# A change to a kernel

A Trainium2 kernel in raw Bass. Each change is traced through the code before it is run; then its result is given, and at the end why.

## The inputs

From the reference program:

~~~python
D_MODEL = 1024
BATCH = 1
SEQ = 512
DEPTH = 1
CHUNK = 64
POOL_WINDOWS = (2, 4, 8, 16)
POOL_GROUPS = len(POOL_WINDOWS)
D_POOL = D_MODEL // 2
POOL_GC = D_POOL // POOL_GROUPS
RWKV_HEAD = 64
D_RWKV = D_MODEL
RWKV_HEADS = D_RWKV // RWKV_HEAD
D_DECAY_LORA = 64
D_AAA_LORA = 64
D_GATE_LORA = 160
D_FF = 4 * D_MODEL
N_BRANCH = 2
D_SHIFTED = 3 * D_RWKV + D_DECAY_LORA + D_AAA_LORA + D_GATE_LORA
D_IN = D_POOL + D_SHIFTED + N_BRANCH * D_MODEL
SHIFT_SPLITS = (D_RWKV, 2 * D_RWKV, 3 * D_RWKV, 3 * D_RWKV + D_DECAY_LORA,
                3 * D_RWKV + D_DECAY_LORA + D_AAA_LORA)
ALPHA = (2 * DEPTH) ** 0.25
BETA = (8 * DEPTH) ** -0.25
LN_EPS = 1e-5
GN_EPS = 64e-5
kernel_name = "hybrid_pool_rwkv7_adaln_deepnorm"
_drawn_inputs = setup_inputs
def setup_inputs(seed: int = 0) -> dict:
    key = jax.random.key(seed)
    ks = jax.random.split(key, 28)
    L = DEPTH
    def nrm(k, shape, scale):
        return jax.random.normal(k, shape, jnp.float32) * scale
    return {
        "x": nrm(ks[0], (BATCH, SEQ, D_MODEL), 1.0),
        "c": nrm(ks[1], (BATCH, D_MODEL), 1.0),
        "w_ada": nrm(ks[2], (L, D_MODEL, 6 * D_MODEL), 0.5 * D_MODEL ** -0.5),
        "b_ada": nrm(ks[3], (L, 6 * D_MODEL), 0.02),
        "w_in": nrm(ks[4], (L, D_MODEL, D_IN), D_MODEL ** -0.5),
        "mu_shift": jax.random.uniform(ks[5], (L, D_SHIFTED), jnp.float32),
        "pool_mix": nrm(ks[6], (L, POOL_GROUPS, POOL_GC, POOL_GC), POOL_GC ** -0.5),
        "pool_scale": 1.0 + nrm(ks[7], (L, D_POOL), 0.1),
        "w_pool_up": nrm(ks[8], (L, D_POOL, D_MODEL), D_POOL ** -0.5),
        "w0": jax.random.uniform(ks[9], (L, D_RWKV), jnp.float32, -4.0, 1.0),
        "w_decay_up": nrm(ks[10], (L, D_DECAY_LORA, D_RWKV), 0.5 * D_DECAY_LORA ** -0.5),
        "a0": nrm(ks[11], (L, D_RWKV), 0.5),
        "w_aaa_up": nrm(ks[12], (L, D_AAA_LORA, D_RWKV), 0.5 * D_AAA_LORA ** -0.5),
        "w_gate_up": nrm(ks[13], (L, D_GATE_LORA, D_RWKV), D_GATE_LORA ** -0.5),
        "k_k": 0.85 + nrm(ks[14], (L, D_RWKV), 0.05),
        "k_a": 1.0 + nrm(ks[15], (L, D_RWKV), 0.05),
        "r_k": nrm(ks[16], (L, RWKV_HEADS, RWKV_HEAD), 0.1),
        "gn_g": 1.0 + nrm(ks[17], (L, D_RWKV), 0.05),
        "gn_b": nrm(ks[18], (L, D_RWKV), 0.02),
        "w_rwkv_up": nrm(ks[19], (L, D_RWKV, D_MODEL), D_RWKV ** -0.5),
        "w_out": nrm(ks[20], (L, D_MODEL, D_MODEL), BETA * D_MODEL ** -0.5),
        "ln1_g": 1.0 + nrm(ks[21], (L, D_MODEL), 0.05),
        "ln1_b": nrm(ks[22], (L, D_MODEL), 0.02),
        "w_ff1": nrm(ks[23], (L, D_MODEL, D_FF), D_MODEL ** -0.5),
        "w_ff2": nrm(ks[24], (L, D_FF, D_MODEL), BETA * D_FF ** -0.5),
        "ln2_g": 1.0 + nrm(ks[25], (L, D_MODEL), 0.05),
        "ln2_b": nrm(ks[26], (L, D_MODEL), 0.02),
    }
def setup_inputs(seed=0):
    import zlib
    import numpy as np
    out = dict(_drawn_inputs(seed))
    spreads = {}
    factors = {'w_decay_up': 5.059,
     'k_k': 8.0,
     'k_a': 5.424,
     'gn_g': 7.825,
     'gn_b': 28.394,
     'ln1_b': 2.713,
     'ln2_b': 2.806,
     'pool_scale': 3.348}
    for name, (base, spread) in spreads.items():
        noise = np.random.default_rng([zlib.crc32(name.encode()), seed]).standard_normal(out[name].shape)
        drawn = base * np.exp(spread * noise) if base else spread * noise
        out[name] = __import__('jax').numpy.asarray(drawn.astype(out[name].dtype))
    for name, factor in factors.items():
        out[name] = (out[name] * factor).astype(out[name].dtype)
    return out
~~~

## The kernel

This version passes the check below. Parts that the changes do not touch are left out, as marked.

~~~python
import itertools
from contextlib import ExitStack
import concourse.bass as bass
from concourse import mybir
P = 128
ALU = mybir.AluOpType
ACT = mybir.ActivationFunctionType
AX_X = mybir.AxisListType.X
F32 = mybir.dt.float32
F32R = mybir.dt.float32r
def build(nc, x, c, w_ada, b_ada, w_in, mu_shift, pool_mix, pool_scale, w_pool_up, w0, w_decay_up, a0,
          w_aaa_up, w_gate_up, k_k, k_a, r_k, gn_g, gn_b, w_rwkv_up, w_out, ln1_g, ln1_b, w_ff1, w_ff2,
          ln2_g, ln2_b, out):
    S, D = x.shape[1], x.shape[2]
    KT = D // P
    TB = S // P
# ... lines 17 to 36 left out
    with ctx:
# ... lines 38 to 43 left out
        def sem(name):
            if name not in sems:
                sems[name] = ctx.enter_context(nc.semaphore(name))
            return sems[name]
        to_512 = sb("to_512", [P, 96])
        xrows, res = same_place(("xrows", [P, TB, D], F32), ("res", [P, KT, S], F32))
        xt2, = same_place(("xt2", [P, TB, D], F32))
# ... lines 51 to 54 left out
        RING = 2
        w_raw = [sb(f"w_raw{s}", [P, KT, P]) for s in range(RING)]
        w_hi = [sb(f"w_hi{s}", [P, KT, P], F32R) for s in range(RING)]
        w_lo = [sb(f"w_lo{s}", [P, KT, P], F32R) for s in range(RING)]
        ln_rows, = same_place(("ln_rows", [P, 2, D], F32))
# ... lines 60 to 73 left out
        ident = sb("ident", [P, P])
        ones_all = sb("ones_all", [P, P])
        ones_col = sb("ones_col", [P, 1])
# ... lines 77 to 80 left out
        norms, inverse = sb("norms", [P, 2 * TB]), sb("inverse", [P, 2 * TB])
        params = sb("params", [P, 2 * P])
        derived = sb("derived", [P, 96])
        mod = sb("mod", [P, 48])
        OMM, OMKA, HW0, HA0, CCOL, CS, HKA, NSH = 0, 27, 35, 43, 51, 59, 67, 75
# ... lines 86 to 95 left out
        IB = NT * BPT
        Q = wk.enter_context(nc.sbuf_tensor("Q", [P, IB + 1, C], F32))
        identS = Q[:, IB, :]
        O = quad_tile("O")
        xvb = [quad_tile(f"xvb{s}") for s in range(2)]
        aa_odd = wk.enter_context(nc.sbuf_tensor("aa_odd", [P, S], F32))
# ... lines 102 to 107 stand in the diff
        ptab = stb("ptab", [P, 2, P])
        ada = [stb(f"ada{s}", [P, D]) for s in range(NADA)]
        acc = stb("acc", [P, 2, D])
        h_rest = [stb(f"h_rest{s}", [P, S]) for s in range(4)]
# ... lines 112 to 117 left out
        gate1 = sb("gate1", [P, D])
        w_hi.append(sb("w_hi2", [P, KT, P], F32R))
        w_lo.append(sb("w_lo2", [P, KT, P], F32R))
# ... lines 121 to 125 left out
        w_hi.append(hi3)
        w_lo.append(lo3)
# ... lines 128 to 132 left out
        stat = sb("stat", [P, 2 * TB, 6])
        b_low = [ctx.enter_context(nc.psum_tensor(f"bank{b}", [P, 512], F32)) for b in range(2)]
        pset = [ctx.enter_context(nc.psum_tensor(f"set{s}", [P, 2, 512], F32)) for s in range(3)]
        bank = [b_low[0][:, :], b_low[1][:, :]] + [pset[b // 2][:, b % 2, :] for b in range(6)]
# ... lines 137 to 143 stand in the diff
            return (t2, right_odd)[n % 2][:, :]
        def h2_f32(f):
            return (t2[:, :], t3[:, :], left[:, 0, :], left[:, 1, :])[f % 4]
        def flat(t):
# ... lines 148 to 159 left out
        def by_half(t, rows=slice(0, P)):
            return Q[rows, t * BPT:(t + 1) * BPT, :].rearrange("p (h g c) v -> p g h (c v)", h=2, g=2)
        def one_g(t, g, rows=slice(0, P)):
# ... lines 163 to 181 left out
        PE_ORDER = ["TB", "TK", "O", "BR0", "BR1", "lora0", "mod", "AT0", "AT1", "TV", "AD0", "AD1", "A2T", "norm0", "A4", "A4T",
                    "D1", "KR0", "KR1", "A8T", "D2", "W0", "inv0", "bonus", "D", "lora1", "K", "HD0", "HD1", "yT", "norm1", "gate",
                    "inv1", "V1", "K2", "TT", "AP0", "AP1", "MR0", "MR1", "N", "OI", "S1", "S2", "S3", "S4", "S5", "S6"]
        BY_ACT = ["TB", "TK", "LT0", "LT1", "TV", "A2T", "A4T", "D1", "D2", "W0", "D", "K", "HD0", "HD1", "V1", "TT", "AP0", "N", "OI"]
# ... lines 186 to 188 left out
        def runs(name, it):
            if name in ("O", "mod", "yT", "gate"):
# ... lines 191 to 195 left out
        made_at = {item: at + 1 for at, item in enumerate(pe_items)}
# ... lines 197 to 292 left out
        before, seen = [], {}
# ... lines 294 to 344 left out
        def der(idx, rows=P):
            return derived[0:rows, idx:idx + 1]
        def cut_to(k, tile):
            src = srcs[k]
            return tile[:, :, :] if src is None else tile[:, 0:src.shape[1], 0:src.shape[2]]
        def raw_part(k):
            return cut_to(k, w_raw[raw_of[k]])
        def part_of(k, buf):
            return cut_to(k, buf[slot_of(k)])
        def two_by(tile):
            return tile[:, :, :].rearrange("p k n -> p (k n)").rearrange("p (i f) -> p i f", i=2)
        def load_chunk(sp, k):
            if raw_before[k] is not None:
                sp.wait_ge(sem("lo_ready"), raw_before[k] + 1)
            if raw_of[k] == 7:
                sp.wait_ge(sem("w_used"), K_PU[KT - 1] + 1)
            sp.dma_start(raw_part(k), srcs[k]).then_inc(sem(f"w_in{raw_of[k]}"), 16)
        LAST_FORM = dict(B11="T2", B12="T3", B21="T4", B22="B22")
        def load_out(sp, o):
            z, at = o // 4, o % 4
            if o >= 3:
                sp.wait_ge(sem("lo_ready"), K_OUT + o - 3 + 1)
            src = w_out[0, 2 * P * at:2 * P * (at + 1), z * S:(z + 1) * S].rearrange("(i p) f -> p i f", p=P)
            sp.dma_start(two_by(w_raw[3 + o % 3]), src).then_inc(sem(f"w_in{3 + o % 3}"), 16)
        def load_quarter(sp, u, name):
# ... lines 370 to 376 left out
            else:
                sp.wait_ge(sem("lo_ready"), K_OUT + {"B11": 6, "B12": 7, "B21": 5}[name] + 1)
            src = w_ff2[0, (4 * u + 2 * i) * P:(4 * u + 2 * i + 2) * P, z * S:(z + 1) * S].rearrange("(i p) f -> p i f", p=P)
            sp.dma_start(two_by(w_raw[raw]), src).then_inc(sem(f"w_in{raw}"), 16)
        PRODUCTS = ((0, 4), (2, 0), (5, 4), (4, 6), (1, 4), (6, 6), (3, 4))
        OPENS = (True, True, False, True, False, False, False)
        FREED_BY = (6, None, 0, 5, 2, 3, 4)
        READ_INTO = ((0, 0), (0, 0), (0, 1), (2, 1), (2, 1), (0, 1), (2, 0))
# ... lines 385 to 389 left out
        def lup_next(sp, n):
            for q in range(2):
                if n >= 1:
                    wait_made(sp, f"lora{q}", n - 2)
                cols = slice((2 * n + q) * P, (2 * n + q + 1) * P)
                sp.dma_start(lup[0:DW, q, 0, :], w_decay_up[0, :, cols]).then_inc(sem("lup_in"), 16)
                sp.dma_start(lup[DW:P, q, 0, :], w_aaa_up[0, :, cols]).then_inc(sem("lup_in"), 16)
        def gup_next(sp, n):
            if n >= 1:
                wait_made(sp, "gate", n)
            for q in range(2):
                cols = slice((2 * n + q) * P, (2 * n + q + 1) * P)
# ... lines 402 to 404 left out
        BACK = ((0, 0, 2), (0, 1, 0), (1, 1, 2), (1, 0, 6))
        PLAIN, LAST = (0, 1, 2, 3, 4, 5, 6), (0, 1, 2, 3, 5, 4, 6)
        LOWS_LAST = LAST
        def wait_low(eng, m, unit, units=0):
            if m in LO_BY_DVE and (unit or m > 3):
                eng.wait_ge(sem("lo_by_dve"), units * 5 + (5 * unit + m - 3))
            elif unit == 0 and m < 4:
                eng.wait_ge(sem("lo_ready"), K_FF + m + 1)
            elif m < 4:
                eng.wait_ge(sem("lo_ready"), units * 6 + (K_FF + 4 + 6 * (unit - 1) + 4 + m + 1))
            else:
                eng.wait_ge(sem("lo_ready"), units * 6 + (K_FF + 4 + 6 * unit + m - 7 + 1))
        def loop_link(eng, counts, q, per, step):
            base, seen = {name: counts.get(name, 0) for name in per}, {}
            def link(ins, name=None):
                name = name or step
                seen[name] = seen.get(name, 0) + 1
                ins.then_inc(sem(name), 1)
                eng.wait_ge(sem(name), q * per[name] + (base[name] + seen[name]))
            return link
        def rounds_done(counts, per, rounds):
            for name, n in per.items():
# ... lines 427 to 441 stand in the diff
            gup_next(sp, 0)
            for k in range(RING, K_UP):
                n = (k - 5) // 6
                if k == first_chunk(0):
# ... lines 446 to 476 left out
            for at, src in enumerate((ln2_g, ln2_b)):
                sp.dma_start(ln_rows[:, at, :], src.to_broadcast([P, D])).then_inc(sem("rows_in"), 16)
# ... lines 479 to 489 left out
            sp.wait_ge(sem("stored"), 16 * TB)
        @block.gpsimd
        def _(pool):
            counts = {}
            def link(ins, name=None):
                key = name or "pool_step"
                counts[key] = counts.get(key, 0) + 1
                ins.then_inc(sem(key), 1)
                pool.wait_ge(sem(key), counts[key])
            link(pool.memset(ptab[:, :, :], 0.0), "ptab_zero")
            link(pool.memset(ident[:, :], 0.0))
            link(pool.affine_select(out=ident[:, :], in_=ident[:, :], compare_op=ALU.not_equal, fill=1.0, base=0,
# ... lines 502 to 509 left out
            link(pool.memset(ones_col[:, :], 1.0), "ones_ready")
            for m in (mBR[:, :, :], mAT[:, :, :], mKR[:, :, :], mLT[:, :], ones_head[:, :]):
                link(pool.memset(m, 1.0))
            link(pool.memset(identS, 0.0))
            link(pool.memset(zero_one[:, :, :], 0.0))
            link(pool.memset(ones_pair[:, :], 0.0))
# ... lines 516 to 523 stand in the diff
                keep_where(mBR[half, 1, :], 0, [[1, C]], -1)
                diagonal_blocks(mAT[half, 0, :], 16, C)
                keep_where(mAT[half, 0, :], -1, [[-1, C]], 1)
                keep_where(mLT[half, :], -1, [[16, C // 16], [0, 16]], -1)
                keep_where(mKR[half, 0, :], -1, [[1, C]], -1)
                keep_where(mKR[half, 1, :], 0, [[1, C]], -1)
                for one in (identS[half, :], zero_one[half, 1, :]):
                    link(pool.affine_select(out=one, in_=one, compare_op=ALU.not_equal, fill=1.0, base=0, pattern=[[-1, C]],
                                            channel_multiplier=1))
# ... lines 533 to 542 stand in the diff
            def y_low(m):
                pool.wait_ge(sem("y_hi_ready"), m + 1)
                link(pool.tensor_tensor(y_lo[:, m, :], y[:, m, :], y_hi[:, m, :].bitcast(F32), ALU.subtract), "y_lo_ready")
            def slot(it, s):
                n = it + 1
# ... lines 548 to 563 left out
                if splitting(it, s) is not None:
                    split_lo(splitting(it, s))
# ... lines 566 to 570 left out
            for k in range(K_UP, K_FF + 1):
                split_lo(k)
            pool.wait_ge(sem("last_x_hat"), 1)
            split_lo(K_FF + 1)
            for f in range(1, KT, 2):
                pool.wait_ge(sem("h2_f32"), f + 1)
                pool.wait_ge(sem("h2_hi"), f + 1)
                link(pool.tensor_tensor(h2_lo[:, f, :], h2_f32(f), h2_hi[:, f, :].bitcast(F32), ALU.subtract), "h2_lo_by_pool")
            for k in (K_FF + 2, K_FF + 3):
                split_lo(k)
            def low_part(link, m, unit, units=0):
                pool.wait_ge(sem("hi_ready"), units * PER + (K_FF + PER * unit + m + 1))
                raw = w_raw[CHUNK_RAW[m] if m < 4 else FORM_RAW[FORMS[m - 4]]]
                link(pool.tensor_tensor(w_lo[SLOT[m]][:, :, :], raw[:, :, :], w_hi[SLOT[m]][:, :, :].bitcast(F32), ALU.subtract), "lo_ready")
            def last_sum(link, unit, units=0):
# ... lines 586 to 588 left out
                link(pool.tensor_tensor(t4, t4, w_raw[FORM_RAW["T2"]][:, :, :], ALU.subtract), "summed_late")
# ... lines 590 to 598 left out
            per = {"lo_ready": 6, "summed_late": 1}
# ... lines 600 to 606 left out
            link(pool.tensor_tensor(xt2[:, 0, :], xt2[:, 0, :], ln_rows[:, 1, :], ALU.add), "out_ready0")
        @block.scalar
        def _(act):
            counts = {}
            def link(ins, name=None):
                key = name or "act_step"
                counts[key] = counts.get(key, 0) + 1
                ins.then_inc(sem(key), 1)
                act.wait_ge(sem(key), counts[key])
            def split_hi(k):
# ... lines 617 to 630 left out
                link(act.activation(part_of(k, w_hi), raw_part(k), ACT.Copy), "hi_ready")
                assert counts["hi_ready"] == k + 1
            def shift_first(k, dst, mucol, rows=P):
                act.wait_ge(sem("w_used"), k + 1)
                link(act.activation(dst, in_bank(k)[0:rows, :], ACT.Copy, scale=der(OMM + mucol, rows)), "kept")
            act.dma_start(crow[:, :], c.rearrange("o (r f) -> (o r) f", f=P)).then_inc(sem("c_in"), 16)
            act.wait_ge(sem("c_cols"), 1)
            link(act.activation(derived[:, CS:CS + KT], derived[:, CCOL:CCOL + KT], ACT.Tanh, scale=0.5), "c_tanh")
# ... lines 639 to 644 left out
                    (1, rows2["ln1_b"], prow(ln1_b)), (1, rows2["ln2_g"], prow(ln2_g)), (1, rows2["ln2_b"], prow(ln2_b)),
                    (1, rows2["mu_tail"], mu_shift[:, 26 * P:26 * P + DG1])]
            act.wait_ge(sem("ptab_zero"), 1)
            for tab, at, src in rows:
# ... lines 649 to 656 stand in the diff
                    act.wait_ge(sem("h_lo_ready"), f - 3)
                link(act.activation(h_rest[f % 4][:, :], h_hi[:, f, :].bitcast(F32), ACT.Identity, bias=der(NSH + f)), "h_unshifted")
            for k in (2, 3):
                split_hi(k)
            for k, (dst, mucol, rows) in enumerate(((xwa, 24, P), (xg0, 25, P), (xg1, 26, DG1))):
# ... lines 662 to 667 left out
                else:
                    link(act.activation(dst[0:rows, :], dst[0:rows, :], ACT.Tanh, scale=0.5), "lora_act")
# ... lines 670 to 682 left out
            def squares(it, q):
# ... lines 684 to 689 left out
                link(act.activation((t1[:, :], rk[:, 1, :])[q], xk[:, q, :], ACT.Square, scale=col(rows1["k_k"] + m)), "squared")
            def lora_tanh(it, q):
# ... lines 692 to 698 left out
                link(act.activation(sg[:, :], ps[:, 0, :], ACT.Tanh, bias=der(HW0 + m), scale=0.5), "lora_taken")
                link(act.activation((aa, aa_odd)[q][:, :], ps[:, 1, :], ACT.Tanh, bias=der(HA0 + m), scale=0.5), "lora_taken")
            def norm_root(it, q):
# ... lines 702 to 705 left out
                link(act.activation(norms[:, :], pset[set_of(f"norm{q}")][:, 0, 0:2 * TB], ACT.Sqrt), "norm_taken")
            def decays(it, q):
# ... lines 708 to 714 left out
                link(act.activation(t4[:, q, :], t5[:, :], ACT.Exp, scale=-EXPM))
                link(act.activation(t3[:, :], t5[:, :], ACT.Exp, scale=EXPM), "exps")
            def flip(dst, src, name):
                for p in range(2):
                    for q in range(2):
                        act.dma_start(dst(p, q), src(p, q)).then_inc(sem(name), 16)
# ... lines 721 to 739 left out
            def load_ada(it, kt):
# ... lines 741 to 745 left out
                act.dma_start(ada_tile(kt), w_ada[0, (tile % KT) * P:(tile % KT + 1) * P, (2 + it) * D:(3 + it) * D]).then_inc(sem(f"ada2_in{int(kt in (2, 4, 6))}"), 16)
# ... lines 747 to 896 left out
            for n in range(1, KT):
# ... lines 898 to 906 left out
                if n == KT - 3:
                    act.wait_ge(sem("x_again"), 16 * TB)
# ... lines 909 to 952 left out
            def split_again(link, m, q, base):
# ... lines 954 to 965 left out
                link(act.activation(w_hi[SLOT[m]][:, :, :], raw[:, :, :], ACT.Copy), "hi_ready")
# ... lines 967 to 979 left out
            per = {"hi_ready": PER, "relu": 4, "hidden_raw": 4, "a_hi": 8}
# ... lines 981 to 984 left out
            def out_tokens(at):
                half, z, first = BACK[at]
                act.wait_ge(sem("turned_back"), at + 1)
                for row in range(2):
                    link(act.activation(xt2[:, 2 * half + row, z * S:(z + 1) * S], bank[first + row], ACT.Copy), "out_tokens")
# ... lines 990 to 993 left out
            link(act.activation(xt2[:, 0, :], xt2[:, 0, :], ACT.Identity, scale=small[:, 36:37], bias=small[:, 40:41]), "first_normed")
            root(1, 1)
        @block.vector
        def _(dve):
            counts = {}
            def link(ins, name=None):
                key = name or "dve_step"
                counts[key] = counts.get(key, 0) + 1
                ins.then_inc(sem(key), 1)
                dve.wait_ge(sem(key), counts[key])
            dve.wait_ge(sem("c_turned"), 1)
# ... lines 1005 to 1011 stand in the diff
                link(dve.tensor_copy(params[:, 0:P], turned[0]))
                link(dve.tensor_copy(params[:, P:2 * P], turned[1]))
                link(dve.tensor_scalar(derived[:, OMM:OMM + 26], turned[0][:, 48:74], -1.0, 1.0, ALU.mult, ALU.add))
                link(dve.tensor_scalar(der(OMM + 26), turned[1][:, 44:45], -1.0, 1.0, ALU.mult, ALU.add))
                link(dve.tensor_scalar(derived[:, OMKA:OMKA + 8], turned[0][:, 98:106], -0.5, 1.0, ALU.mult, ALU.add))
# ... lines 1017 to 1042 stand in the diff
                                              in1=dst[:, 1:S], op0=ALU.mult, op1=ALU.add), "shifted")
                assert counts["shifted"] == k + 1
            for k, (dst, mu_ap, rows) in enumerate(((xwa, col(48 + 24), P), (xg0, col(48 + 25), P), (xg1, col(P + 44, DG1), DG1))):
                shift_rest(k, dst[0:rows, :], mu_ap, rows)
                if k:
                    dve.wait_ge(sem("lora_act"), k + 1)
                    link(dve.tensor_scalar(dst[0:rows, :], dst[0:rows, :], 0.5, 0.5, ALU.mult, ALU.add), "lora_ready")
# ... lines 1050 to 1061 left out
            def keep_zero_one(x, z, name, it):
                wait_made(dve, name, it)
                keep(dve.tensor_tensor(two_halves(x, z, int(name[2])), psum_pair(set_of(name)), over_half(zero_one), ALU.add), name, it)
            def keep_plus_one(tile, product, name, it):
# ... lines 1066 to 1068 left out
                keep(dve.tensor_tensor(blocks(tile), psum16(set_of(product)), over16(identS), ALU.add), name, it)
            def keep_sums(x, z, x_more, z_more, name, it):
                wait_made(dve, name, it)
                h = int(name[2])
                keep(dve.tensor_tensor(two_halves(x, z, h), psum_pair(set_of(name)), two_halves(x_more, z_more, h), ALU.add), name, it)
            def pool_step(g, step):
                w, u = 2 << g, UP[g]
                cur, nxt = (t2, t3) if step % 2 else (t3, t2)
                if step == 0:
                    dve.wait_ge(sem("pool_in"), g + 1)
                    link(dve.tensor_copy(nxt[:, 0:1], u[:, 0:1]))
                    link(dve.tensor_tensor(nxt[:, 1:S], u[:, 1:S], u[:, 0:S - 1], ALU.add))
                elif step <= g:
                    d = 1 << step
                    link(dve.tensor_copy(nxt[:, 0:d], cur[:, 0:d]))
                    link(dve.tensor_tensor(nxt[:, d:S], cur[:, d:S], cur[:, 0:S - d], ALU.add))
                else:
                    link(dve.tensor_tensor(cur[:, 0:w], cur[:, 0:w], rec[:, 0:w], ALU.mult))
                    link(dve.tensor_tensor(u[:, 0:w], cur[:, 0:w], u[:, 0:w], ALU.subtract))
                    link(dve.scalar_tensor_tensor(out=u[:, w:S], in0=cur[:, w:S], scalar=1.0 / w, in1=u[:, w:S],
                                                  op0=ALU.mult, op1=ALU.subtract), "pooled_up")
            def decay_sums(n, q):
                m = 2 * n + q
                dve.wait_ge(sem("lora_taken"), 2 * m + 1)
                link(dve.tensor_scalar(sg[:, :], sg[:, :], 0.5, 0.5, ALU.mult, ALU.add))
                if m:
                    dve.wait_ge(sem("exps"), m)
                link(dve.tensor_tensor_scan(t5[:, :], scanm[:, :], sg[:, :], 0.0, ALU.mult, ALU.add), "scanned")
# ... lines 1097 to 1133 left out
            def project(it, s):
# ... lines 1135 to 1137 left out
                if s in at and first_chunk(it) + at[s] < NCHUNK:
                    k = first_chunk(it) + at[s]
                    dst, mucol, _, _ = projected(k)
                    shift_rest(k, dst, col(48 + mucol))
            def slot(it, s):
# ... lines 1143 to 1167 left out
                if s == 2 and tail:
                    cols = slice(8 + 8 * it, 16 + 8 * it)
                    wait_made(dve, "mod", it)
                    link(dve.tensor_tensor(mod[:, cols], pset[set_of("mod")][:, 0, 0:KT], params[:, cols], ALU.add), "mod2")
# ... lines 1172 to 1232 left out
                if s == 14:
                    if prep:
                        norm_inverse(n, 1)
                    if tail:
                        pair = slice(2 * (it - 1), 2 * it)
# ... lines 1238 to 1273 left out
                if work and s in ADA_USED:
                    kt = ADA_USED.index(s)
                    total = ada_sum(it)
# ... lines 1277 to 1331 left out
            def low_tile(link, m, unit, units=0):
                dve.wait_ge(sem("hi_ready"), units * PER + (K_FF + PER * unit + m + 1))
# ... lines 1334 to 1356 left out
            def part(j, z):
# ... lines 1358 to 1363 left out
            def take(link, unit, at, row, units=0, sequence=PLAIN):
                wait_half(unit, sequence.index(at), row, units)
                half, z = READ_INTO[at][0] // 2, READ_INTO[at][1]
# ... lines 1367 to 1386 left out
            def take_out(j, z):
                if j < TB - 1:
                    dve.wait_ge(sem("out_made"), (TB - 1) * z + j + 1)
# ... lines 1390 to 1409 left out
            dve.wait_ge(sem("rows_ready"), TB)
# ... lines 1411 to 1475 left out
            def turned_statistics(at):
                half, z, first = BACK[at]
                for row in range(2):
                    j = 2 * half + row
                    if half == 0:
# ... lines 1481 to 1483 left out
                    link(dve.bn_stats(stat[:, 2 * j + z, :], bank[first + row] if half else xt2[:, j, z * S:(z + 1) * S]))
            def gain(j):
                mean = small[:, 20 + 2 * j:21 + 2 * j]
                if j < 2:
                    link(dve.scalar_tensor_tensor(out=xt2[:, j, :], in0=xt2[:, j, :], scalar=mean, in1=ln_rows[:, 0, :],
                                                  op0=ALU.subtract, op1=ALU.mult))
                    return
                for half, z, first in BACK[2:]:
                    columns_of = slice(z * S, (z + 1) * S)
                    link(dve.scalar_tensor_tensor(out=xt2[:, j, columns_of], in0=bank[first + j % 2], scalar=mean, in1=ln_rows[:, 0, columns_of],
                                                  op0=ALU.subtract, op1=ALU.mult))
            def shift(j):
                link(dve.scalar_tensor_tensor(out=xt2[:, j, :], in0=xt2[:, j, :], scalar=small[:, 36 + j:37 + j], in1=ln_rows[:, 1, :],
                                              op0=ALU.mult, op1=ALU.add), f"out_ready{j}")
# ... lines 1498 to 1517 left out
            shift(2)
            gain(3)
            shift(3)
            gain(1)
            shift(1)
        @block.tensor
        def _(pe):
# ... lines 1525 to 1554 stand in the diff
                width = srcs[k].shape[2]
                return in_bank(k)[0:width, :], w[slot_of(k)][:, kt, 0:width], hx[:, kt, :]
            def first_chunk_part(k, f, term):
                o, w, hx = terms_of(k, 3 * f + term)
# ... lines 1559 to 1581 stand in the diff
                    pe.wait_ge(sem("shifted"), k - 1)
                by_term = [3 * kt + term for term in (0, 1) for kt in range(KT)] + [3 * kt + 2 for kt in range(KT)]
                for at, m in enumerate(by_term):
                    if at == 2 * KT:
                        pe.wait_ge(sem("lo_ready"), k + 1)
# ... lines 1587 to 1590 left out
            def gemm_piece():
                k, part = 5 + pieces_done[0] // 6, pieces_done[0] % 6
                pieces_done[0] += 1
                if part == 0:
                    pe.wait_ge(sem("lo_ready"), k + 1)
# ... lines 1596 to 1601 left out
                for m in range(4 * part, 4 * part + 4):
                    o, w, hx = terms_of(k, m)
                    mm = pe.matmul(o, w, hx, start=(m == 0), stop=(m == 3 * KT - 1))
                if part == 5:
# ... lines 1606 to 1619 left out
            def by_head(t, p, q, c):
                return at_block(t, slice(N * p, N * p + N), q, c)
            def by_pair(t, p, q, c):
                return at_block(t, slice(C * q, C * q + C), p, c)
            def two_blocks(x, z, rows, g, c):
                first, second = block_of(x, g, c), IB if z == IB else block_of(z, g, c)
                return Q[rows, first:second + 1:second - first, :]
            def to_pairs(name, it, terms, back=0, chunks=range(NCH)):
                wait_set_free(pe, name, it)
                ps = pset[set_of(name)]
                for c in chunks:
                    for m, (left, right) in enumerate(terms):
                        for p in range(2):
                            for q in range(2):
                                mm = pe.matmul(ps[C * q:C * q + C, p, c * C:(c + 1) * C], by_head(left, p, q, c), by_head(right, p, q, c - back),
                                               start=(m == 0), stop=(m == len(terms) - 1), skip_group_check=True)
                signal(mm, name, it)
            def to_heads(name, it, terms):
                wait_set_free(pe, name, it)
                ps = pset[set_of(name)]
                for c in range(NCH):
                    for m, (left, right) in enumerate(terms):
                        for p in range(2):
                            for q in range(2):
                                mm = pe.matmul(ps[N * p:N * p + N, q, c * C:(c + 1) * C], by_pair(left, p, q, c), by_pair(right, p, q, c),
                                               start=(m == 0), stop=(m == len(terms) - 1), skip_group_check=True)
# ... lines 1646 to 1703 left out
            def modulation(it):
                pe.wait_ge(sem("ada2_used"), KT * it)
                wait_set_free(pe, "mod", it)
# ... lines 1707 to 1735 left out
            def slot(it, s):
# ... lines 1737 to 1804 left out
                if s == 12 and work:
                    pe.wait_ge(sem("lt_masked"), it + 1)
                    wait_kept(pe, "D", it)
# ... lines 1808 to 1842 left out
                if s == 19 and work:
                    wait_kept(pe, "TB", it)
# ... lines 1845 to 1866 left out
            def product(k, o, hi, lo, free, ready=None, more=0):
                kts = srcs[k].shape[1]
                pe.wait_ge(sem("lo_ready"), more + (k + 1))
# ... lines 1870 to 1888 left out
            def mix_pool(g):
# ... lines 1890 to 1892 left out
                pe.matmul(bank[4 + g % 2], wmix[:, g, :], UP[g][:, :], start=True, stop=True).then_inc(sem("pool_mixed"), 1)
# ... lines 1894 to 1898 left out
            def turn_back(at):
                half, z, first = BACK[at]
# ... lines 1901 to 1907 left out
            def quarters(unit, free, units=0, last=False):
                sequence = LAST if last else PLAIN
                for place, at in enumerate(sequence):
                    form, first = PRODUCTS[at]
                    wait_low(pe, 4 + (LOWS_LAST if last else PLAIN)[at], unit, units)
                    w = [two_by(half[SLOT[4 + at]]) for half in (w_hi, w_lo)]
                    for row in range(2):
# ... lines 1915 to 1918 left out
                        for b in range(2):
                            to = bank[first + row][:, b * S // 2:(b + 1) * S // 2]
# ... lines 1921 to 1949 left out
            for o in range(NOUT):
# ... lines 1951 to 1955 left out
                pe.wait_ge(sem("lo_ready"), k + 1)
# ... lines 1957 to 1969 left out
            pe.wait_ge(sem("out_taken"), TB)
# ... lines 1971 to 1984 left out
            for kt in range(KT):
# ... lines 1986 to 1991 left out
                for n in range(2):
                    k = K_FF + n
                    if kt == 0:
                        pe.wait_ge(sem("lo_ready"), k + 1)
# ... lines 1996 to 2053 left out
~~~

## The check

Each version is built for the chip and then run in the instruction-level simulator with its race detector on. The run must end, and the outputs must be finite and agree with the reference within bounds. A version can fail by a data race, a semaphore race, a deadlock, NaN or inf, wrong values, a read of memory that it has not written, or a refusal by the build. The simulator fills memory that was never written with NaN and refuses most reads of bytes that still belong to an earlier tile.

## Change 1, to the kernel above

~~~diff
--- before.py
+++ after.py
@@ -102,6 +102,8 @@
         wk.close()
         st = ExitStack()
         NADA = 10
+        ADA_TILES = [(half, sec, pair) for half in range(2) for sec in range(2) for pair in range(4)]
+        BY_PRODUCT = [pair >= 2 + half for half, sec, pair in ADA_TILES]
         def stb(name, shape, dt=F32):
             return st.enter_context(nc.sbuf_tensor(name, shape, dt))
         xtok = stb("xtok", [P, TB, D])
@@ -137,7 +139,7 @@
         def in_bank(k):
             return bank[6 + k] if k < 2 else bank[k % 2]
         def x_bank(f):
-            return bank[(2, 3, 4, 5, 0, 1)[f % 6]]
+            return bank[2 + f % 4]
         def halves(ap):
             return ap.rearrange("p (a t) -> p a t", a=2)
         def right(n):
@@ -427,15 +429,28 @@
                 counts[name] = counts.get(name, 0) + n * rounds
         @block.sync
         def _(sp):
-            for q in range(2 * KT):
-                sec, kt = (1, 0)[q // KT], q % KT
+            def load_first_ada(q):
+                half, sec, pair = ADA_TILES[q]
                 if q >= NADA:
-                    sp.wait_ge(sem("ada_used"), q - NADA + 1)
-                sp.dma_start(ada[q % NADA][:, :], w_ada[0, kt * P:(kt + 1) * P, sec * D:(sec + 1) * D]).then_inc(sem(f"ada_in{q % NADA}"), 16)
+                    if BY_PRODUCT[q - NADA]:
+                        sp.wait_ge(sem("ada_multiplied"), sum(BY_PRODUCT[:q - NADA + 1]))
+                    else:
+                        sp.wait_ge(sem("ada_used"), q - NADA + 1 - sum(BY_PRODUCT[:q - NADA + 1]))
+                first = (1, 0)[sec] * D + half * S
+                src = w_ada[0, 2 * pair * P:2 * (pair + 1) * P, first:first + S].rearrange("(i p) f -> p i f", p=P)
+                sp.dma_start(ada[q % NADA][:, :].rearrange("p (i f) -> p i f", i=2), src).then_inc(sem(f"ada_in{q % NADA}"), 16)
+            def load_x(half):
+                for j in range(TB):
+                    sp.dma_start(xtok[:, j, half * S:(half + 1) * S],
+                                 x[0, j * P:(j + 1) * P, half * S:(half + 1) * S]).then_inc(sem(f"x_in{half}_{j}"), 16)
+            for q in range(KT):
+                load_first_ada(q)
             for k in range(2):
                 load_chunk(sp, k)
-            for j in range(TB):
-                sp.dma_start(xtok[:, j, :], x[0, j * P:(j + 1) * P, :]).then_inc(sem(f"x_in{j}"), 16)
+            load_x(0)
+            for q in range(KT, 2 * KT):
+                load_first_ada(q)
+            load_x(1)
             for k in range(2, RING):
                 load_chunk(sp, k)
             lup_next(sp, 0)
@@ -516,8 +531,14 @@
             link(pool.memset(ones_all[:, :], 1.0 / D))
             for t in range(16):
                 link(pool.memset(rec[:, t:t + 1], 1.0 / (t + 1)))
+            def split_lo(k):
+                pool.wait_ge(sem("hi_ready"), k + 1)
+                link(pool.tensor_tensor(part_of(k, w_lo), raw_part(k), part_of(k, w_hi).bitcast(F32), ALU.subtract), "lo_ready")
             for z in range(2):
                 half = slice(z * C, (z + 1) * C)
+                if z == 1:
+                    split_lo(0)
+                    split_lo(1)
                 link(pool.memset(ones_pair[half, z:z + 1], 1.0))
                 diagonal_blocks(mBR[half, 0, :], 16, C)
                 keep_where(mBR[half, 0, :], -1, [[1, C]], -1)
@@ -533,10 +554,7 @@
             diagonal_blocks(ones_head[:, :], N, P)
             link(pool.memset(scanm[:, :], 1.0))
             link(pool.memset(scanm[:, :].rearrange("p (c t) -> p c t", t=C)[:, :, 0:1], 0.0), "consts_ready")
-            def split_lo(k):
-                pool.wait_ge(sem("hi_ready"), k + 1)
-                link(pool.tensor_tensor(part_of(k, w_lo), raw_part(k), part_of(k, w_hi).bitcast(F32), ALU.subtract), "lo_ready")
-            for k in range(5):
+            for k in range(2, 5):
                 split_lo(k)
             def over_tokens(dc):
                 return dc[:, :, :, :].rearrange("p h g c -> p (h g c)").unsqueeze(2).to_broadcast([P, 16, C])
@@ -649,8 +667,9 @@
                 act.dma_start(ptab[at:at + src.shape[0], tab, 0:src.shape[1]], src).then_inc(sem("params_in"), 16)
             for k in range(2):
                 split_hi(k)
-            act.wait_ge(sem("mod_ready"), 3)
             for f in range(KT):
+                if f % 4 == 0:
+                    act.wait_ge(sem("mod_ready"), 3 * (f // 4 + 1))
                 act.wait_ge(sem("x_turned"), f + 1)
                 link(act.activation(h_hi[:, f, :], x_bank(f), ACT.Identity, scale=mod[:, 8 + f:9 + f], bias=mod[:, f:f + 1]), "h_hi_ready")
                 if f >= 4:
@@ -1005,7 +1024,7 @@
             link(dve.tensor_copy(derived[:, CCOL:CCOL + KT], bank[0][:, 2 * P:2 * P + KT]), "c_cols")
             dve.wait_ge(sem("c_tanh"), 1)
             link(dve.tensor_scalar(derived[:, CS:CS + KT], derived[:, CS:CS + KT], 0.5, 0.5, ALU.mult, ALU.add))
-            link(dve.tensor_tensor(derived[:, CS:CS + KT], derived[:, CS:CS + KT], derived[:, CCOL:CCOL + KT], ALU.mult))
+            link(dve.tensor_tensor(derived[:, CS:CS + KT], derived[:, CS:CS + KT], derived[:, CCOL:CCOL + KT], ALU.mult), "c_scaled")
             def parameters():
                 dve.wait_ge(sem("param_cols"), 1)
                 turned = [bank[0][:, tab * P:(tab + 1) * P] for tab in range(2)]
@@ -1017,26 +1036,41 @@
                 link(dve.tensor_scalar(derived[:, HKA:HKA + 8], turned[0][:, 98:106], 0.5, None, ALU.mult))
                 link(dve.tensor_scalar(derived[:, HW0:HW0 + 8], turned[0][:, 74:82], 0.5, None, ALU.mult))
                 link(dve.tensor_scalar(derived[:, HA0:HA0 + 8], turned[0][:, 82:90], 0.5, None, ALU.mult), "params_taken")
-            for q in range(2 * KT):
-                kt, half = q % KT, q // KT
-                if q == 10:
-                    parameters()
+            def sum_ada(q):
+                half, sec, pair = ADA_TILES[q]
                 dve.wait_ge(sem(f"ada_in{q % NADA}"), 16 * (q // NADA + 1))
-                if kt == 0:
-                    link(dve.tensor_scalar(acc[:, half, :], ada[q % NADA][:, :], der(CS), None, ALU.mult), "ada_used")
-                else:
-                    link(dve.scalar_tensor_tensor(out=acc[:, half, :], in0=ada[q % NADA][:, :], scalar=der(CS + kt),
-                                                  in1=acc[:, half, :], op0=ALU.mult, op1=ALU.add), "ada_used")
-            dve.wait_ge(sem("mod_done"), 1)
-            link(dve.scalar_tensor_tensor(out=mod[:, 8:16], in0=bank[1][:, 0:8], scalar=1.0, in1=params[:, 8:16], op0=ALU.add, op1=ALU.add),
-                 "mod_ready")
-            link(dve.tensor_tensor(mod[:, 0:8], bank[1][:, 8:16], params[:, 0:8], ALU.add), "mod_ready")
-            link(dve.scalar_tensor_tensor(out=derived[:, NSH:NSH + 8], in0=bank[1][:, 8:16], scalar=-1.0, in1=params[:, 0:8], op0=ALU.mult,
-                                          op1=ALU.subtract), "mod_ready")
-            for f in range(KT):
+                total = acc[:, sec, half * S:(half + 1) * S]
+                for i in range(2):
+                    kt, part = 2 * pair + i, ada[q % NADA][:, i * S:(i + 1) * S]
+                    if kt == 0:
+                        link(dve.tensor_scalar(total, part, der(CS), None, ALU.mult))
+                    else:
+                        link(dve.scalar_tensor_tensor(out=total, in0=part, scalar=der(CS + kt), in1=total, op0=ALU.mult, op1=ALU.add),
+                             "ada_used" if i else None)
+            def first_modulation(half):
+                scale, shift = slice(8 + 4 * half, 12 + 4 * half), slice(4 * half, 4 * half + 4)
+                dve.wait_ge(sem("mod_done"), half + 1)
+                link(dve.scalar_tensor_tensor(out=mod[:, scale], in0=bank[1][:, shift], scalar=1.0, in1=params[:, scale], op0=ALU.add, op1=ALU.add),
+                     "mod_ready")
+                link(dve.tensor_tensor(mod[:, shift], bank[1][:, scale], params[:, shift], ALU.add), "mod_ready")
+                link(dve.scalar_tensor_tensor(out=derived[:, NSH + 4 * half:NSH + 4 * half + 4], in0=bank[1][:, scale], scalar=-1.0,
+                                              in1=params[:, shift], op0=ALU.mult, op1=ALU.subtract), "mod_ready")
+            def h_low(f):
                 dve.wait_ge(sem("h_unshifted"), f + 1)
                 link(dve.scalar_tensor_tensor(out=h_lo[:, f, :], in0=x_bank(f), scalar=mod[:, 8 + f:9 + f], in1=h_rest[f % 4][:, :], op0=ALU.mult,
                                               op1=ALU.subtract), "h_lo_ready")
+            for q in (0, 1, 4, 5):
+                sum_ada(q)
+            parameters()
+            first_modulation(0)
+            sum_ada(8)
+            for f, q in enumerate((9, 10, 12, 13)):
+                h_low(f)
+                sum_ada(q)
+            sum_ada(14)
+            first_modulation(1)
+            for f in range(4, KT):
+                h_low(f)
             def shift_rest(k, dst, mu_ap, rows=P):
                 dve.wait_ge(sem("kept"), k + 1)
                 link(dve.scalar_tensor_tensor(out=dst[:, 1:S], in0=in_bank(k)[0:rows, 0:S - 1], scalar=mu_ap,
@@ -1525,30 +1559,43 @@
             pe.wait_ge(sem("ident_ready"), 1)
             pe.wait_ge(sem("c_in"), 16)
             pe.transpose(bank[0][:, 2 * P:2 * P + KT], crow[:, :], ident[0:KT, 0:KT]).then_inc(sem("c_turned"), 1)
+            pe.wait_ge(sem("c_scaled"), 1)
+            def multiply_ada(q, first=False):
+                half, sec, pair = ADA_TILES[q]
+                pe.wait_ge(sem(f"ada_in{q % NADA}"), 16 * (q // NADA + 1))
+                for i in range(2):
+                    for f in range(4):
+                        to = 8 * sec + 4 * half + f
+                        mm = pe.matmul(bank[1][:, to:to + 1], ada[q % NADA][:, i * S + f * P:i * S + (f + 1) * P], der(CS + 2 * pair + i),
+                                       start=first and i == 0 and f == 0, stop=False, skip_group_check=True)
+                mm.then_inc(sem("ada_multiplied"), 1)
+            def multiply_sum(half, sec, used):
+                pe.wait_ge(sem("ada_used"), used)
+                for f in range(4):
+                    to = 8 * sec + 4 * half + f
+                    mm = pe.matmul(bank[1][:, to:to + 1], acc[:, sec, half * S + f * P:half * S + (f + 1) * P], ones_col[:, :],
+                                   start=False, stop=True, skip_group_check=True)
+                return mm
+            multiply_ada(2, True)
+            multiply_ada(3)
             pe.wait_ge(sem("params_in"), 16 * 15)
             pe.wait_ge(sem("c_cols"), 1)
             for tab in range(2):
                 mm = pe.transpose(bank[0][:, tab * P:(tab + 1) * P], ptab[:, tab, :], ident[:, :])
             mm.then_inc(sem("param_cols"), 1)
             pe.wait_ge(sem("ones_ready"), 1)
-            for half in range(2):
-                pe.wait_ge(sem("ada_used"), KT * (half + 1))
-                for f in range(KT):
-                    mm = pe.matmul(bank[1][:, 8 * half + f:8 * half + f + 1], acc[:, half, f * P:(f + 1) * P],
-                                   ones_col[:, :], start=True, stop=True)
-            mm.then_inc(sem("mod_done"), 1)
-            def turn_x(f, j):
-                mm = pe.transpose(x_bank(f)[:, j * P:(j + 1) * P], xtok[:, j, f * P:(f + 1) * P], ident[:, :])
-                if j == TB - 1:
-                    mm.then_inc(sem("x_turned"), 1)
-            for j in range(TB):
-                pe.wait_ge(sem(f"x_in{j}"), 16)
-                for f in range(6):
-                    if (f, j) == (4, 0):
-                        pe.wait_ge(sem("params_taken"), 1)
-                    if (f, j) == (5, 0):
-                        pe.wait_ge(sem("mod_ready"), 3)
-                    turn_x(f, j)
+            multiply_sum(0, 0, 2)
+            multiply_ada(6)
+            multiply_ada(7)
+            multiply_sum(0, 1, 4).then_inc(sem("mod_done"), 1)
+            def turn_x(half):
+                for j in range(TB):
+                    pe.wait_ge(sem(f"x_in{half}_{j}"), 16)
+                    for f in range(4 * half, 4 * half + 4):
+                        mm = pe.transpose(x_bank(f)[:, j * P:(j + 1) * P], xtok[:, j, f * P:(f + 1) * P], ident[:, :])
+                        if j == TB - 1:
+                            mm.then_inc(sem("x_turned"), 1)
+            turn_x(0)
             def terms_of(k, m):
                 kt, term = m // 3, m % 3
                 w, hx = ((w_hi, h_hi), (w_hi, h_lo), (w_lo, h_hi))[term]
@@ -1559,23 +1606,38 @@
                 mm = pe.matmul(o, w, hx, start=(f, term) == (0, 0), stop=(f, term) == (KT - 1, 1))
                 if (f, term) == (KT - 1, 1):
                     mm.then_inc(sem("w_used"), 1)
+            def feed_first(f):
+                pe.wait_ge(sem("h_hi_ready"), f + 1)
+                pe.wait_ge(sem("lo_ready"), 1)
+                first_chunk_part(0, f, 0)
+                first_chunk_part(0, f, 2)
+            def feed_second(f):
+                pe.wait_ge(sem("lo_ready"), 2)
+                for term in (0, 2, 1):
+                    first_chunk_part(1, f, term)
+            def feed_first_low(f):
+                pe.wait_ge(sem("h_lo_ready"), f + 1)
+                first_chunk_part(0, f, 1)
+            for f in range(4):
+                feed_first(f)
+                feed_first_low(f)
+            multiply_ada(11)
+            feed_second(0)
+            feed_second(1)
+            multiply_sum(1, 0, 7)
+            feed_second(2)
+            multiply_ada(15)
+            multiply_sum(1, 1, 10).then_inc(sem("mod_done"), 1)
+            feed_second(3)
+            turn_x(1)
             LAG = 2
-            for f in range(KT + LAG):
+            for f in range(4, KT + LAG):
                 if f < KT:
-                    pe.wait_ge(sem("h_hi_ready"), f + 1)
-                    pe.wait_ge(sem("lo_ready"), 1)
-                    first_chunk_part(0, f, 0)
-                    first_chunk_part(0, f, 2)
-                if f >= LAG:
-                    pe.wait_ge(sem("lo_ready"), 2)
-                    for term in (0, 2, 1):
-                        first_chunk_part(1, f - LAG, term)
+                    feed_first(f)
+                if f >= 4 + LAG:
+                    feed_second(f - LAG)
                 if f < KT:
-                    pe.wait_ge(sem("h_lo_ready"), f + 1)
-                    first_chunk_part(0, f, 1)
-                if f < 2:
-                    for j in range(TB):
-                        turn_x(6 + f, j)
+                    feed_first_low(f)
             for k in range(2, 5):
                 pe.wait_ge(sem("hi_ready"), k + 1)
                 if k >= 4:
~~~

### Trace

1. Hunks in order.
 - Setup: `ADA_TILES`, `BY_PRODUCT`; tile q is (half, sec, pair), q = 8·half + 4·sec + pair. No new buffer.
 - `x_bank`: banks 2..5 only, formerly 2,3,4,5,0,1.
 - sync: half-row ada loads into ten slots, semaphores `ada_in*`, `ada_used`, new `ada_multiplied`; x in halves, `x_in{half}_{j}`.
 - gpsimd: `split_lo(0)` and `split_lo(1)` moved ahead into the z loop (`lo_ready`).
 - scalar: `mod_ready` waited as 3, then 6.
 - vector: `c_scaled`; ada sums over ten tiles; modulation in halves; `h_low` interleaved.
 - tensor: ada products into bank 1, sums by `ones_col`, x turned by halves, chunks 0 and 1 fed around them.

2. Tile split. `pair >= 2 + half` marks q = 2,3,6,7 (half 0) and 11,15 (half 1). The vector queue takes 0,1,4,5, then 8, then 9,10,12,13, then 14. That is all 16, each once. `ada_used` is incremented once per tile (`"ada_used" if i else None`), reaching 10. `multiply_sum` waits 2 (tiles 0,1), 4 (4,5), 7 (8,9,10) and 10 (12,13,14). Each matches the set whose sum it reads.

3. Slot reuse. Does each reload wait for the right reader?
 - q=10 replaces 0: `ada_used` ≥ 1-0 = 1.
 - q=11 replaces 1: ≥ 2.
 - q=12 replaces 2: `ada_multiplied` ≥ 1; q=13 replaces 3: ≥ 2.
 - q=14 replaces 4: `ada_used` ≥ 5-2 = 3; q=15 replaces 5: ≥ 4.
 The vector order 0,1,4,5 and the tensor order 2,3 fit. The increment rides on the last matmul of a tile, and the Trainium skill's TensorE page says matmuls complete in program order. Second loads are awaited with `16 * (q // NADA + 1)` = 32, and each is issued only after the reader saw 16, so no two loads share a count in flight.

4. Addresses. The load source rows are `2*pair*P + i*P + p`, so row block kt = 2·pair+i; destination [128,2,512] equals the source shape, and 2·512 floats fill the D = 1024 slot. Columns start at `(1, 0)[sec] * D + half * S`: sec 0 is scale, sec 1 shift. Product columns are `8*sec + 4*half + f`. In `first_modulation(0)`, `bank[1][:, shift]` is columns 0..3 (sec 0), with `params[:, 8:12]`; `bank[1][:, scale]` is 8..11 (sec 1), with `params[:, 0:4]`. Half 1 uses 4..7 and 12..15 alike. NSH gets -(shift), third increment, so 3 and 6 cover it.

5. Bank 1 accumulation. Only q=2, i=0, f=0 has `start=True`. Does column 4, first written by q=11 with start False, add to rubbish? The PSUM page says a first matmul clears the bits of the whole bank in the written quadrants; M = 128 covers all four. Nothing printed set bits on 4..7 or 8..15 in between: the c and parameter transposes go to bank 0, x to 2..5, chunks 0 and 1 to 6 and 7. The first touch overwrites, later ones add; no later start clears an open sum. `skip_group_check=True` is on every such matmul.

6. Operand readiness. `der(CS + ...)` is read after `c_scaled` ≥ 1, which the last CS multiply increments. That multiply needs `c_turned`, `c_cols` and `c_tanh`; the tensor queue emits its transpose before waiting. `ones_col` follows `ones_ready`. Columns 59..66 are not rewritten by `parameters()`, whose ranges are OMM 0..26, OMKA, HW0, HA0 and HKA.

7. Bank 1 collisions. The vector reads it after `mod_done` 1; the next tensor write there is `multiply_ada(11)`, after `feed_first`, whose `h_hi_ready` follows the scalar's `mod_ready` ≥ 3. So the reading is over. The second reading follows `mod_done` 2; chunk 3 in bank 1 comes after `h_hi_ready` 5, hence after `mod_ready` 6. Held apart.

8. Removed waits. `params_taken` and `mod_ready` on the tensor queue guarded banks 0 and 1 as x banks. Bank 0 is next written by chunk 2; by then `h_hi_ready` has shown `mod_ready`, which follows `parameters()` on the vector queue with links. The removed guards are replaced.

9. x banks. f and f+4 share one bank. `turn_x(1)` writes bank 2 after `feed_first_low(3)`, that is `h_lo_ready` ≥ 4, so the vector has read f = 0..3; the scalar's reads are earlier still, through `h_unshifted`. In `turn_x(0)`, x_turned rises at j = 3 for f = 0 while the tensor writes bank 3: different banks. The later loop waits `h_lo_ready` 8 before leaving, so banks 2..5 are free for later sets. `h_rest[f % 4]` keeps its `h_lo_ready` guard f-3.

10. Chunk sums. Chunk 0 starts at (0,0), ends at (7,1) in `feed_first_low(7)`. Chunk 1 starts in `feed_second(0)` with term 0, does 0..3, then f = 6..9 feed 4..7, ending with term 1. `w_used` is incremented for chunk 0 at f=7, then chunk 1 at f=9, so the order holds. h_lo for f-2 was awaited two trips earlier.

11. Is there a cycle? Tensor waits at `h_lo_ready` 4: vector needs tiles 8,9,10,12 before `h_low(3)`. Sync issues 8, 9, then 10 (`ada_used` 1), 11, 12 (`ada_multiplied` 1), all already granted. Tiles 13..15 need 2, 3 and 4, granted before `mod_done` 1. `load_x(1)` follows q=15 with no wait. The vector then waits `mod_done` 2, which needs `ada_used` 10 (tile 14) already emitted. Scalar at f=4 waits 6. No cycle.

12. gpsimd. `split_lo(0)` now waits `hi_ready` 1 midway through the masks. Scalar's path there needs `ident`, `ptab_zero` and `ones` made earlier, not the remaining masks, on the printed lines. `lo_ready` still counts 0,1,2,...; `split_lo` is defined before use; `consts_ready` still follows all masks.

13. Unseen: any wait elsewhere on `ada_used` 16, on an old `x_in{j}`, or the release of the `st` area. These lines are left out; the verdict does not rest on them. In the printed lines tensor reads of ada, acc and xtok precede `w_used`.

14. Weighing: the riskiest access is the start-less accumulation in bank 1 with a vector reading between; the single `start=True` and the `h_hi_ready` wait before `multiply_ada(11)` close it. No printed line leaves a fault, so a pass is expected.

Verdict before the run: it passes the check (chance of passing: 87 in 100).

### Result

The version passed the check. It also gave the right result on a Trainium2 chip.

## Why change 1 passed

A near version failed with a semaphore race:

~~~text
SemaphoreRace: PE (I-4637) waits for semaphore $110 x_in0 >= 16, which can be met by SP (I-62) (incremented it to 16) and also by SP (I-80) (incremented it to 32): on hardware the wait may pass after either.
~~~

From that version to this one:

~~~diff
--- before.py
+++ after.py
@@ -443,5 +443,5 @@
                 for j in range(TB):
                     sp.dma_start(xtok[:, j, half * S:(half + 1) * S],
-                                 x[0, j * P:(j + 1) * P, half * S:(half + 1) * S]).then_inc(sem(f"x_in{j}"), 16)
+                                 x[0, j * P:(j + 1) * P, half * S:(half + 1) * S]).then_inc(sem(f"x_in{half}_{j}"), 16)
             for q in range(KT):
                 load_first_ada(q)
@@ -1591,5 +1591,5 @@
             def turn_x(half):
                 for j in range(TB):
-                    pe.wait_ge(sem(f"x_in{j}"), 16 * (half + 1))
+                    pe.wait_ge(sem(f"x_in{half}_{j}"), 16)
                     for f in range(4 * half, 4 * half + 4):
                         mm = pe.transpose(x_bank(f)[:, j * P:(j + 1) * P], xtok[:, j, f * P:(f + 1) * P], ident[:, :])
~~~

The easiest place to break was the completion count of the halved x loads. `load_x(0)` and `load_x(1)` each issue one DMA per j into the same row block of `xtok`. Between them sync issues tiles 8 to 15 and waits only on `ada_used` and `ada_multiplied`, never on x having landed, so both DMAs of one j can be in flight together.

What keeps it right is `.then_inc(sem(f"x_in{half}_{j}"), 16)` with `pe.wait_ge(sem(f"x_in{half}_{j}"), 16)`: each semaphore has one DMA, so 16 has one meaning.

The near version differs only there. It used `x_in{j}` for both halves, waiting for `16 * (half + 1)`. The message names that pair: the wait `x_in0 >= 16` on PE (I-4637) can be met by SP (I-62), raising it to 16, or by SP (I-80), raising it to 32.

The rule is the checker's, by the message, and the Trainium skill's DMA page gives the chip's reason: a DMA's engines finish independently, so a later DMA's early increments can fill an earlier one's count. On a chip the near version could therefore transpose x that has not fully landed; not run there.

The trace in hindsight. The forecast was right, but no step tested the x semaphores. Step 1 lists `x_in{half}_{j}`; step 11 notes that "load_x(1) follows q=15 with no wait", the fact that makes a shared count dangerous, without drawing that. Step 3 asks the right question, for the ada loads alone. Step 14 names the bank 1 sums as riskiest; the near run points elsewhere.

False: step 12, "needs `ident`, `ptab_zero` and `ones`". On the printed lines scalar's `split_hi(k)` for 0 and 1 stands before its `mod_ready` wait; the ones serve `mod_done` and so come later.

Steps 12 and 13 rest partly on left-out lines; the result settles their doubts for the simulator, and the chip run gave the right result.

To carry over. When one DMA per row block is split into two that may be in flight together and a wait is to cover the first alone, check that each has its own completion semaphore, or that something orders the second behind the wait on the first or behind the first's completion.
